# A change to a kernel

A Trainium2 kernel in raw Bass. Each change is traced through the code before it is run; then its result is given, and at the end why.

## The inputs

From the reference program:

~~~python
D_MODEL = 2048
BATCH = 1
SEQ = 128
DEPTH = 1
DEC_BATCH = 1
DEC_SEQ = 512
PAST_LEN = 128
GRID_W = 64
A_HEADS = 16
A_KV_HEADS = 4
A_GROUP = A_HEADS // A_KV_HEADS
A_HEAD_DIM = 64
A_WIDTH = A_HEADS * A_HEAD_DIM
A_KV_WIDTH = A_KV_HEADS * A_HEAD_DIM
WINDOW = 128
BLOCK = 128
ROPE_BASE = 10000.0
M_HEADS = 4
M_HEAD_DIM = 256
M_WIDTH = M_HEADS * M_HEAD_DIM
M_CHUNK = 64
EPS = 1e-6
NEG_INF = -1e30
SPLITS = (A_WIDTH, A_KV_WIDTH, A_KV_WIDTH, A_WIDTH,
          M_WIDTH, M_WIDTH, M_WIDTH, M_WIDTH, M_WIDTH, 4 * M_HEADS,
          D_MODEL, D_MODEL)
IN_WIDTH = sum(SPLITS)
kernel_name = 'hybrid_mlstm_swa_diffusion_step'
_drawn_inputs = setup_inputs
def setup_inputs(seed: int = 0) -> dict:
    key = jax.random.key(seed)
    ks = jax.random.split(key, 20)
    f32 = jnp.float32
    def nrm(k, shape, scale=1.0):
        return jax.random.normal(k, shape, f32) * scale
    H = M_HEADS
    forget_bias = jnp.linspace(3.0, 6.0, H, dtype=f32)
    zeros_h = jnp.zeros((H,), f32)
    b_gates = nrm(ks[13], (DEPTH, 4 * H), 0.01) + jnp.concatenate([zeros_h, forget_bias, zeros_h, forget_bias])[None, :]
    return {
        'x_prompt': nrm(ks[0], (BATCH, SEQ, D_MODEL)),
        'x_sample': nrm(ks[1], (DEC_BATCH, DEC_SEQ, D_MODEL)),
        'cache_k': nrm(ks[2], (DEC_BATCH, DEPTH, PAST_LEN, A_KV_HEADS, A_HEAD_DIM)),
        'cache_v': nrm(ks[3], (DEC_BATCH, DEPTH, PAST_LEN, A_KV_HEADS, A_HEAD_DIM)),
        'state_C': nrm(ks[4], (DEC_BATCH, DEPTH, 2, M_HEADS, M_HEAD_DIM, M_HEAD_DIM), 0.1),
        'state_n': nrm(ks[5], (DEC_BATCH, DEPTH, 2, M_HEADS, M_HEAD_DIM), 0.1),
        'state_m': nrm(ks[6], (DEC_BATCH, DEPTH, 2, M_HEADS)),
        'c': nrm(ks[7], (DEC_BATCH, D_MODEL)),
        'c_ctx': nrm(ks[8], (D_MODEL,)),
        'w_ada': nrm(ks[9], (DEPTH, D_MODEL, 3 * D_MODEL), 0.5 * D_MODEL ** -0.5),
        'b_ada': nrm(ks[10], (DEPTH, 3 * D_MODEL), 0.02),
        'norm_pre_w': 1.0 + nrm(ks[11], (DEPTH, D_MODEL), 0.02),
        'norm_post_w': 1.0 + nrm(ks[12], (DEPTH, D_MODEL), 0.02),
        'w_in': nrm(ks[14], (DEPTH, D_MODEL, IN_WIDTH), D_MODEL ** -0.5),
        'b_gates': b_gates,
        'mlstm_norm_w': 1.0 + nrm(ks[15], (DEPTH, M_WIDTH), 0.02),
        'attn_sink': nrm(ks[16], (DEPTH, A_HEADS), 0.5),
        'w_proj_a': nrm(ks[17], (DEPTH, M_WIDTH, D_MODEL), M_WIDTH ** -0.5),
        'w_proj_b': nrm(ks[18], (DEPTH, A_WIDTH, D_MODEL), A_WIDTH ** -0.5),
        'w_out': nrm(ks[19], (DEPTH, D_MODEL, D_MODEL), D_MODEL ** -0.5),
    }
def setup_inputs(seed=0):
    import zlib
    import numpy as np
    out = dict(_drawn_inputs(seed))
    spreads = {}
    factors = {'state_n': 4.036,
     'state_m': 2.704,
     'norm_post_w': 24.817,
     'mlstm_norm_w': 24.791,
     'attn_sink': 33.924,
     'cache_k': 5.813,
     'cache_v': 4.86}
    for name, (base, spread) in spreads.items():
        noise = np.random.default_rng([zlib.crc32(name.encode()), seed]).standard_normal(out[name].shape)
        drawn = base * np.exp(spread * noise) if base else spread * noise
        out[name] = __import__('jax').numpy.asarray(drawn.astype(out[name].dtype))
    for name, factor in factors.items():
        out[name] = (out[name] * factor).astype(out[name].dtype)
    return out
~~~

## The kernel

This version passes the check below. Parts that the changes do not touch are left out, as marked.

~~~python
from contextlib import ExitStack
import numpy as np
import concourse.bass as bass
from concourse import mybir
F32 = mybir.dt.float32
F32R = mybir.dt.float32r
ALU = mybir.AluOpType
ACT = mybir.ActivationFunctionType
AX_X = mybir.AxisListType.X
P = 128
D = 2048
KT = D // P
LAT, CTX = 512, 128
TOK = LAT + CTX
HALF_TOK = TOK // 2
NB = LAT // P
A_HEADS, KV_HEADS, HD = 16, 4, 64
M_HEADS, MD = 4, 256
EPS = 1e-6
# ... lines 20 to 22 left out
COL_M = 2560
COL_SCAN = 7680
COL_MERGE = 7696
RB_K, RB_V, RB_Z = 8, 10, 12
# ... lines 27 to 42 stand in the diff
        t[:, C_BAND + 512 * i:C_BAND + 512 * i + P] = lo
        t[:, C_BAND + 512 * i + 256:C_BAND + 512 * i + 384] = hi
    pos = np.arange(LAT)
    freq = np.float32(10000.0) ** (-np.arange(16, dtype=np.float32) / np.float32(16))
    for d in range(P):
        at = (pos // 64 if d % 64 < 32 else pos % 64).astype(np.float32)
# ... lines 49 to 52 left out
class Chain:
    def __init__(self, eng, sem):
        self.eng, self.sem, self.n, self.i, self.per = eng, sem, 0, 0, 0
    def link(self, ins):
        ins.then_inc(self.sem, 1)
        self.n += 1
        self.eng.wait_ge(self.sem, self.n + self.per * self.i)
    def enter(self, i, per):
        self.start, self.i, self.per = self.n, i, per
# ... lines 62 to 65 left out
def hybrid_layer(nc, x_prompt, x_sample, cache_k, cache_v, state_C, state_n, state_m, c, c_ctx, w_ada, b_ada,
                 norm_pre_w, norm_post_w, w_in, b_gates, mlstm_norm_w, attn_sink, w_proj_a, w_proj_b, w_out,
                 constants, y_prompt, y_sample, new_k, new_v, new_C, new_n, new_m):
    proj = nc.dram_tensor("proj_dram", (RB_ALL * P, TOK), F32, kind="Internal").ap()
    rrow = nc.dram_tensor("rrow_dram", (2 * M_HEADS, TOK), F32, kind="Internal").ap()
    gsum = nc.dram_tensor("gsum_dram", (P, 2 * D), F32, kind="Internal").ap()
    w_in_v = w_in[0].rearrange("(k p) n -> p k n", p=P)
    w_ada_v = w_ada[0].rearrange("(k p) n -> p k n", p=P)
# ... lines 74 to 76 left out
    with ExitStack() as ctx:
        def sb(name, shape, dt=F32):
            return ctx.enter_context(nc.sbuf_tensor(name, shape, dt))
        def sem(name):
            return ctx.enter_context(nc.semaphore(name))
        bank = [ctx.enter_context(nc.psum_tensor(f"bank{i}", [P, 512], F32)) for i in range(8)]
        ab = bank[4:8]
        XH = sb("XH", [P, KT, TOK], F32R)
        XL = sb("XL", [P, KT, TOK], F32R)
        Y = sb("Y", [P, KT, TOK])
        RAW = sb("RAW", [P, 4, 1024])
# ... lines 88 to 98 stand in the diff
        COLS = sb("COLS", [P, 5, 100])
        COLH = sb("COLH", [P, 5, 4])
        M0B = sb("M0B", [P, 2, M_HEADS])
        M0H = sb("M0H", [P, 2])
        MNH = sb("MNH", [P, 2])
        ENM = sb("ENM", [P, 5, 2])
        DEN = sb("DEN", [P, 2])
        ZERO = sb("ZERO", [P, 8])
        HP = sb("HP", [P, 1])
# ... lines 108 to 113 stand in the diff
            cursor[0] += n
            assert cursor[0] <= 11500, cursor[0]
            v = WORK[:, at:at + n]
            return v.rearrange(shape, **kw) if shape else v
        GI, GF, GT, GB, GM = (work(TOK) for _ in range(5))
        BIAS = work(2)
# ... lines 120 to 129 stand in the diff
        band = [AC[:, C_BAND - C_PERM + 512 * i:C_BAND - C_PERM + 512 * (i + 1)] for i in range(3)]
        cos, sin = AC[:, C_COS - C_PERM:C_SIN - C_PERM], AC[:, C_SIN - C_PERM:C_END - C_PERM]
        QT = work(2 * TOK, "p (c t) -> p c t", c=2)
        ZT = work(2 * TOK, "p (c t) -> p c t", c=2)
# ... lines 134 to 180 left out
        SSQ = work(20, "p (b n) -> p b n", b=5)
        SQS = work(512)
        OR = Y[:, :, :].rearrange("p k t -> p (k t)").rearrange("p (b n) -> p b n", b=5)
        XT = OR
        rows_in, const_in, x_in, aconst_in = sem("rows_in"), sem("const_in"), sem("x_in"), sem("aconst_in")
# ... lines 186 to 198 stand in the diff
        scan_in, scan_t, scan_e, scan_ln, scan_rows, scan_stored = (
            sem(n) for n in ("scan_in", "scan_t", "scan_e", "scan_ln", "scan_rows", "scan_stored"))
        cols_psum, cols_done = sem("cols_psum"), sem("cols_done")
        pads_zero, att_in, prep_psum, roped, kv_out, kvo_ready, ez_done = (
            sem(n) for n in ("pads_zero", "att_in", "prep_psum", "roped", "kv_out", "kvo_ready", "ez_done"))
        s_psum, neg_max, probs, probs_t, probs_t_sb, o_psum, o_ready, ot_psum, yb_done = (
            sem(n) for n in ("s_psum", "neg_max", "probs", "probs_t", "probs_t_sb", "o_psum", "o_ready", "ot_psum",
                             "yb_done"))
        ones_col, ml_in, ml_gates_in, ml_vt, ml_vt_sb, ml_s, ml_pre, ml_decay, ml_p, ml_sp, ml_pp, ml_w, ml_qs, ml_kw = (
            sem(n) for n in ("ones_col", "ml_in", "ml_gates_in", "ml_vt", "ml_vt_sb", "ml_s", "ml_pre", "ml_decay", "ml_p",
# ... lines 209 to 214 left out
        sig_done, merged = sem("sig_done"), sem("merged")
        m_hi, m_lo, gw_psum, gw_done = sem("m_hi"), sem("m_lo"), sem("gw_psum"), sem("gw_done")
        o_copied, o_sq, o_ms, o_root, o_y, stored = (
            sem(n) for n in ("o_copied", "o_sq", "o_ms", "o_root", "o_y", "stored"))
        xr_in = [sem(f"xr_in{i}") for i in range(5)]
        act_chain, dve_chain, pool_chain = sem("act_chain"), sem("dve_chain"), sem("pool_chain")
        block = ctx.enter_context(nc.Block())
        @block.sync
        def _(sp):
            sp.dma_start(CK[:, :], constants[:, 0:C_PERM]).then_inc(const_in, 16)
# ... lines 225 to 242 stand in the diff
                sp.dma_start(RAW[:, slot, :].rearrange("p (k n) -> p k n", k=k), src).then_inc(raw_in[slot], 16)
            def in_tile(t, i, col):
                for x in range(2):
# ... lines 246 to 259 stand in the diff
                sp.dma_start(AR[:, q % 2, :].rearrange("p (k n) -> p k n", k=2),
# ... lines 261 to 273 stand in the diff
            sp.wait_ge(gada_used, 32)
# ... lines 275 to 280 stand in the diff
                sp.wait_ge(kv_out, 32 * g + 16)
                rows = proj[bass.ds(HD * g + RB_K * P, HD), :]
                for e in range(2):
                    sp.dma_start(KK[HD * e:HD * e + HD, P:P + LAT], rows[:, 0:LAT]).then_inc(att_in, 16)
                sp.dma_start(QT, proj[bass.ds(256 * g, 256), :].rearrange("(c p) t -> p c t", p=P)).then_inc(att_in, 16)
                for e in range(2):
                    sp.dma_start(KK[HD * e:HD * e + HD, 768:896], rows[:, LAT:TOK]).then_inc(att_in, 16)
                    sp.dma_start(CKG[:, HD * e:HD * e + HD], cache_k[0, 0, :, g, :]).then_inc(att_in, 16)
                sp.dma_start(VVT[0:HD, :], proj[bass.ds(HD * g + RB_V * P, HD), :]).then_inc(att_in, 16)
# ... lines 290 to 293 left out
            with sp.Fori(0, 4) as g:
                for k in range(L1_TILES):
                    col = COL_MERGE + P * k + 2 * P * g if k < 2 else COL_M + P * (k - 2) + 10 * P * g
# ... lines 297 to 344 left out
            for b in range(5):
                sp.wait_ge(o_y, b + 1)
                dst = y_sample[0, b * P:(b + 1) * P, :] if b < NB else y_prompt[0]
                sp.dma_start(dst, OR[:, b, :]).then_inc(stored, 16)
# ... lines 349 to 352 left out
        def _(pool):
            chain = Chain(pool, pool_chain)
            nc.gpsimd.memset(HP[:, :], -0.5).then_inc(mnull, 1)
# ... lines 356 to 374 stand in the diff
                at = 32 * (r // 8)
                pool.dma_start(BIAS[at:at + 4, col:col + 1],
                               b_gates[0, r:r + 4].rearrange("(p o) -> p o", o=1)).then_inc(scan_in, 16)
            for r in range(2):
                pool.dma_start(M0R[32 * r:32 * r + 4, :],
                               state_m[0, 0, r].rearrange("(p o) -> p o", o=1)).then_inc(scan_in, 16)
# ... lines 381 to 394 stand in the diff
                        end = TOK - 1 if r == 0 else LAT
                        pool.dma_start(rrow[4 * r:4 * r + 4, :], GF[at:at + 4, :]).then_inc(scan_stored, 16)
                        pool.dma_start(new_m[0, 0, r].rearrange("(p o) -> p o", o=1),
# ... lines 398 to 404 stand in the diff
            chain.link(nc.gpsimd.memset(KK[:, 0:P], 0.0))
            nc.gpsimd.memset(KK[:, P + LAT:2 * P + LAT], 0.0).then_inc(pads_zero, 1)
            with pool.Fori(0, KV_HEADS) as g:
# ... lines 408 to 443 left out
            for b in range(5):
                if b == 3:
                    pool.wait_ge(lo_done, 2 * T_END)
                src = x_sample[0, b * P:(b + 1) * P, :] if b < NB else x_prompt[0]
                pool.dma_start(XRB[b], src).then_inc(xr_in[b], 16)
            pool.wait_ge(o_ms, 1)
            nc.gpsimd.tensor_tensor(RSTD[:, :], SS[:, :], HP[:, 0:1].to_broadcast([P, 5]), ALU.pow).then_inc(o_root, 1)
        @block.scalar
# ... lines 452 to 464 stand in the diff
                                               bank[2 * (t % 2) + n][:, 0:HALF_TOK], ACT.Copy)
                ins.then_inc(out_ready, 1)
            chain = Chain(act, act_chain)
            def sigmoid(out, z):
                chain.link(nc.scalar.activation(out, z, ACT.Exp, scale=-1.0))
                chain.link(nc.scalar.activation(out, out, ACT.Ln, bias=1.0))
# ... lines 471 to 499 stand in the diff
                    nc.scalar.activation(GB[0:36, :], GB[0:36, :], ACT.Ln, bias=1.0).then_inc(scan_ln, 1)
            with act.Fori(0, 4) as ch:
                for k in range(4):
# ... lines 503 to 505 left out
            with act.Fori(0, KV_HEADS) as kv:
# ... lines 507 to 516 left out
                def copy_pt(u):
# ... lines 518 to 520 left out
                    lo, cols = (P, 512) if u < 2 else (0, 512) if u < 8 else (0, P)
# ... lines 522 to 538 left out
            with act.Fori(0, M_HEADS) as h:
                chain.enter(h, 4)
                def decays():
                    act.wait_ge(ml_pre, h + 1)
                    for r in range(2):
                        for i in range(NB):
                            lo = p_at(r, i, i)
# ... lines 546 to 589 left out
            def out_squares(n, nst):
                for b in range(5):
# ... lines 592 to 594 left out
                    nc.scalar.activation(SQS, bank[b][:, :], ACT.Square,
                                         accum_out=SSQ[:, b, bass.ds(n + nst, 1)]).then_inc(o_sq, 1)
# ... lines 597 to 609 left out
        def _(dve):
            chain = Chain(dve, dve_chain)
            V = nc.vector
            def lo(i, per, gs):
                dve.wait_ge(hi_done, per * i + (gs + 1))
                V.tensor_tensor(WL[:, gs % 2, :], RAW[:, gs % 4, :], WH[:, gs % 2, :].bitcast(F32),
                                ALU.subtract).then_inc(lo_done, 1)
            dve.wait_ge(silu_e, 1)
# ... lines 618 to 663 stand in the diff
                    chain.link(V.tensor_scalar(GI[R, :], GI[R, :], BIAS[R, 0:1], None, ALU.add))
                    chain.link(V.tensor_scalar(GT[R, :], GF[R, :], BIAS[R, 1:2], None, ALU.add))
                    V.scalar_tensor_tensor(GB[R, :], GT[R, :], -1.0, GT[R, :], ALU.mult, ALU.min).then_inc(scan_t, 1)
                    dve.wait_ge(scan_ln, 1)
                    chain.link(V.scalar_tensor_tensor(GT[R, :], GT[R, :], 0.0, GB[R, :], ALU.min, ALU.subtract))
                    for r in range(2):
                        at = slice(32 * r, 32 * r + 4)
                        for c0, c1 in ((0, LAT), (LAT, TOK)):
                            cs = slice(c0, c1) if r == 0 else slice(c1 - 1, c0 - 1 if c0 else None, -1)
                            first = M0R[at, :] if c0 == 0 else 0.0
                            V.tensor_tensor_scan(GB[at, cs], GT[at, cs], GT[at, cs], 0.0, ALU.add, ALU.bypass)
                            chain.link(V.tensor_tensor_scan(GM[at, cs], GT[at, cs], GI[at, cs], first, ALU.add, ALU.max))
                    for r in range(2):
                        at = slice(32 * r, 32 * r + 4)
                        V.tensor_tensor(TA[at, :], GI[at, :], GB[at, :], ALU.subtract)
# ... lines 679 to 692 stand in the diff
                            acc = GACC[:, v, bass.ds(512 * ch, 512)]
                            at = 2 * q + k + 16 * v
                            ins = V.scalar_tensor_tensor(acc, AR[:, q % 2, 512 * k:512 * k + 512], VC[:, at:at + 1],
                                                         acc, ALU.mult, ALU.add)
                        if k == 0:
# ... lines 698 to 703 stand in the diff
                chain.enter(kv, PER_KV)
                def prepare():
                    dve.wait_ge(prep_psum, kv + 1)
# ... lines 707 to 899 left out
            def merge(i, u):
# ... lines 901 to 903 left out
                for gi in range(2):
                    for n in range(2):
                        cs = slice(n * HALF_TOK, (n + 1) * HALF_TOK)
# ... lines 907 to 921 left out
            def out_copy(n, nst):
                dve.wait_ge(w_used, 8 * n + (2 * T_OUT + 8 * nst + 8))
                for b in range(5):
                    cs = bass.ds(512 * n + 512 * nst, 512)
                    V.tensor_tensor(OR[:, b, cs], bank[b][:, :], GW[:, b // NB, cs], ALU.mult).then_inc(o_copied, 1)
            def gate_rows(j):
                dve.wait_ge(gw_psum, j + 1)
                cs = slice(512 * (j % 4), 512 * (j % 4) + 512)
# ... lines 930 to 948 left out
            for b in range(5):
                dve.wait_ge(xr_in[b], 16)
                V.scalar_tensor_tensor(OR[:, b, :], OR[:, b, :], RSTD[:, b:b + 1], XRB[b],
                                       ALU.mult, ALU.add).then_inc(o_y, 1)
        @block.tensor
        def _(pe):
            def transpose(out, in_, k=P):
                return pe.transpose(out, in_, ident[0:k, 0:k])
            pe.wait_ge(const_in, 16)
            pe.wait_ge(rows_in, 16 * 5)
# ... lines 959 to 999 stand in the diff
                for k in range(8):
                    if k_wait is not None:
                        pe.wait_ge(k_wait, k0 + k + 1)
                    for wi, (w, x) in enumerate(((wh, XH), (wh, XL), (wl, XH))):
                        for n in range(2):
                            ins = pe.matmul(banks[n][:, 0:HALF_TOK], w[:, k, :],
                                            x[:, k0 + k, n * HALF_TOK:(n + 1) * HALF_TOK],
# ... lines 1007 to 1032 stand in the diff
                def prepare():
                    pe.wait_ge(att_in, 11 * 16 * kv + 11 * 16)
                    pe.wait_ge(yb_done, 10 * kv + 1)
# ... lines 1036 to 1041 left out
                def scores(u):
# ... lines 1043 to 1049 left out
                    for e in range(2):
                        at = slice(HD * e, HD * e + HD)
# ... lines 1052 to 1218 left out
def kernel(**inputs):
# ... lines 1220 to 1223 left out
    for name in _INS:
        a = np.ascontiguousarray(inputs[name])
        arrays[f"in_{name}_dram"] = a
        args.append(nc.dram_tensor(f"in_{name}_dram", a.shape, mybir.dt.from_np(a.dtype), kind="ExternalInput").ap())
    arrays["constants_dram"] = shape_constants()
    args.append(nc.dram_tensor("constants_dram", (P, C_END), F32, kind="ExternalInput").ap())
    for i, shape in enumerate(_OUTS):
        args.append(nc.dram_tensor(f"out_{i}_dram", shape, F32, kind="ExternalOutput").ap())
# ... lines 1232 to 1234 left out
~~~

## The check

Each version is built for the chip and then run in the instruction-level simulator with its race detector on. The run must end, and the outputs must be finite and agree with the reference within bounds. A version can fail by a data race, a semaphore race, a deadlock, NaN or inf, wrong values, a read of memory that it has not written, or a refusal by the build. The simulator fills memory that was never written with NaN and refuses most reads of bytes that still belong to an earlier tile. The race detector takes semaphore waits and drains, with what follows from them, as order. Queue order serves between TensorE's matmuls and transposes, except in the row-tile case below; on another engine it does not order a compute instruction's write after an earlier compute instruction's read, whatever the distance. It also counts as data races, when nothing orders them, two engines on one PSUM bank and 32-partition quadrant, reads included; two matmuls from different row tiles of one tiling mode into one bank and quadrant; and two Pool instructions in which different Q7 cores both read or both write the same 16 partitions, the cores being counted from each operand's start partition. A wait on an engine's compute instruction covers its earlier compute instructions. Most reads of SBUF or PSUM bytes last written under another tensor's name are refused, padding included.

## Change 1, to the kernel above

~~~diff
--- before.py
+++ after.py
@@ -27,16 +27,33 @@
 RB_MQ, RB_MK, RB_MV, RB_MO, RB_MZ = 20, 28, 36, 44, 52
 RB_SCAN, RB_GA, RB_GB = 60, 61, 77
 RB_ALL = 93
-T_L0, T_L1, T_L2, T_MERGE, T_OUT, T_END = 5, 21, 69, 93, 109, 125
+T_L0, T_L1, T_L2, T_MERGE, T_OUT, T_END = 2, 18, 66, 90, 106, 122
 L1_TILES, L2_TILES = 12, 6
-ADA_USES = 16
-C_IDENT, C_TRIF, C_TRIB, C_PERM, C_BAND, C_COS, C_SIN, C_END = 0, 128, 256, 384, 512, 2048, 2560, 3072
+START_RAW, START_W = 6, 4
+START = []
+for _j in range(8):
+    START += [("ada", _j, _q) for _q in range(8)]
+    if _j >= 2:
+        START.append(("tiles", _j - 2, 0))
+START += [("tiles", 6, 0), ("tiles", 7, 0)]
+N_START = len(START)
+def start_at(kind, j, q=0):
+    return START.index((kind, j, q))
+def start_w(g):
+    return g % START_W if g < N_START - 2 else g - (N_START - 2)
+def start_w_free(g):
+    return max((p for p in range(g) if start_w(p) == start_w(g)), default=-1) + 1
+def start_raw_count(g):
+    return sum(16 if START[p][0] == "ada" else 32 for p in range(g % START_RAW, g + 1, START_RAW))
+WIDE_FREE = max(p for p in range(N_START) if start_w(p) >= 2) + 1
+C_IDENT, C_TRIF, C_TRIB, C_SEL, C_PERM, C_BAND, C_COS, C_SIN, C_END = 0, 128, 256, 384, 392, 520, 2056, 2568, 3080
 def shape_constants():
     t = np.zeros((P, C_END), np.float32)
     row, col = np.arange(P)[:, None], np.arange(P)[None, :]
     t[:, C_IDENT:C_IDENT + P] = row == col
     t[:, C_TRIF:C_TRIF + P] = np.where(row <= col, 0.0, NEG)
     t[:, C_TRIB:C_TRIB + P] = np.where(row >= col, 0.0, NEG)
+    t[0:4, C_SEL:C_SEL + 2] = np.array([[1, 0], [0, 1], [1, 0], [0, 1]], np.float32)
     t[:, C_PERM:C_PERM + P] = np.where(col % 32 < 16, -1.0 * (row == col + 16), 1.0 * (row == col - 16))
     left, right, full = np.where(col >= row, 0.0, NEG), np.where(col <= row, 0.0, NEG), np.full((P, P), NEG)
     for i, (lo, hi) in enumerate(((full, right), (left, right), (left, full))):
@@ -88,11 +105,12 @@
         WH = sb("WH", [P, 2, 1024], F32R)
         WL = sb("WL", [P, 2, 1024], F32R)
         OUTS = sb("OUTS", [P, 2, TOK])
-        CK = sb("CK", [P, 384])
+        CK = sb("CK", [P, C_PERM])
         ROWS = sb("ROWS", [88, P])
         VC = sb("VC", [P, 88])
         MODS = sb("MODS", [P, 32, 2])
         SCL = sb("SCL", [P, KT, 2])
+        CS = sb("CS", [P, KT, 4], F32R)
         ONES = sb("ONES", [P, P])
         SS = sb("SS", [P, 5])
         RSTD = sb("RSTD", [P, 5])
@@ -108,6 +126,7 @@
         WORK = sb("WORK", [P, 11500])
         ident = CK[:, 0:P]
         tri = [CK[:, P:2 * P], CK[:, 2 * P:3 * P]]
+        sel = CK[0:4, C_SEL:C_SEL + 2]
         cursor = [0]
         def work(n, shape=None, **kw):
             at = cursor[0]
@@ -120,10 +139,17 @@
         M0R = work(1)
         TA = work(TOK)
         AR = work(2048, "p (s n) -> p s n", s=2)
-        SQ = AR.rearrange("p s n -> p (s n)")
-        MR = work(1024, "p (u n) -> p u n", u=2)
+        MR = work(512)
+        SCN = work(TOK)
         cursor[0] = 11500 - 2 * D
         GACC = work(2 * D, "p (v n) -> p v n", v=2)
+        SQ = GACC[:, 0, :]
+        XTG = WORK[:, 0:4 * TOK].rearrange("p (k t) -> p k t", k=4)
+        start_raw = [RAW[:, s, :] for s in range(4)] + [AR[:, s, :] for s in range(2)]
+        wide_h = XH[:, 12:16, :].rearrange("p k t -> p (k t)")
+        wide_l = XL[:, 12:16, :].rearrange("p k t -> p (k t)")
+        start_wh = [WH[:, 0, :], WH[:, 1, :], wide_h[:, 0:1024], wide_h[:, 1024:2048]]
+        start_wl = [WL[:, 0, :], WL[:, 1, :], wide_l[:, 0:1024], wide_l[:, 1024:2048]]
         cursor[0] = 0
         AC = work(C_END - C_PERM)
         perm = AC[:, 0:P]
@@ -186,13 +212,18 @@
         m0_in, mnull = sem("m0_in"), sem("mnull")
         raw_in = [sem(f"raw_in{i}") for i in range(4)]
         gada_in = [sem(f"gada_in{i}") for i in range(2)]
-        mr_zero = sem("mr_zero")
-        silu_e, silu_done, rows_t, vc_done = sem("silu_e"), sem("silu_done"), sem("rows_t"), sem("vc_done")
-        ada_used, ada_row, ada_t, ada_out = sem("ada_used"), sem("ada_row"), sem("ada_t"), sem("ada_out")
+        start_in = [sem(f"start_in{i}") for i in range(START_RAW)]
+        start_hi, start_lo, start_used = sem("start_hi"), sem("start_lo"), sem("start_used")
+        tiles_done, tiles_out, tiles_spilled, scan_spilled = (
+            sem(n) for n in ("tiles_done", "tiles_out", "tiles_spilled", "scan_spilled"))
+        silu_e, silu_done, rows_t, vc_done, cs_done = (
+            sem(n) for n in ("silu_e", "silu_done", "rows_t", "vc_done", "cs_done"))
+        ada_row, ada_t, ada_out = sem("ada_row"), sem("ada_t"), sem("ada_out")
         gada_used, gacc_init, gacc_stored = sem("gada_used"), sem("gacc_init"), sem("gacc_stored")
         gacc_zero, gs_in, ones_set = sem("gacc_zero"), sem("gs_in"), sem("ones_set")
         sq_done, ms_done, rstd_done, xn_done = sem("sq_done"), sem("ms_done"), sem("rstd_done"), sem("xn_done")
-        scl_done, xt_psum, u_done, u_hi, u_lo = sem("scl_done"), sem("xt_psum"), sem("u_done"), sem("u_hi"), sem("u_lo")
+        scl_done, xt_psum, xt_out = sem("scl_done"), sem("xt_psum"), sem("xt_out")
+        u_done, u_hi, u_lo = sem("u_done"), sem("u_hi"), sem("u_lo")
         hi_done, lo_done, w_used = sem("hi_done"), sem("lo_done"), sem("w_used")
         out_ready = sem("out_ready")
         spilled = [sem(f"spilled{i}") for i in range(2)]
@@ -225,18 +256,27 @@
             for r0, src, n in ((0, c[0], 16), (16, c_ctx, 16), (32, norm_pre_w[0], 16), (48, b_ada[0, 0:4096], 32),
                                (80, mlstm_norm_w[0], 8)):
                 sp.dma_start(ROWS[r0:r0 + n, :], src.rearrange("(r p) -> r p", p=P)).then_inc(rows_in, 16)
-            def ada_chunk(ch):
-                for q in range(8):
-                    if not (isinstance(ch, int) and q < 4):
-                        sp.wait_ge(ada_used, 8 * ch + (q - 3))
-                    sp.dma_start(RAW[:, q % 4, :].rearrange("p (k n) -> p k n", k=2),
-                                 w_ada_v[:, 2 * q:2 * q + 2, bass.ds(512 * ch, 512)]).then_inc(raw_in[q % 4], 16)
-            ada_chunk(0)
+            def start_load(g):
+                kind, j, q = START[g]
+                s = g % START_RAW
+                if g >= START_RAW:
+                    sp.wait_ge(start_lo, g - START_RAW + 1)
+                if kind == "ada":
+                    col = 512 * (j // 2) + D * (j % 2)
+                    sp.dma_start(start_raw[s].rearrange("p (k n) -> p k n", k=2),
+                                 w_ada_v[:, 2 * q:2 * q + 2, col:col + 512]).then_inc(start_in[s], 16)
+                else:
+                    dst = start_raw[s][:, 0:768].rearrange("p (k n) -> p k n", k=2)
+                    sp.dma_start(dst[:, :, 0:256], w_in_v[:, 2 * j:2 * j + 2, 0:256]).then_inc(start_in[s], 16)
+                    sp.dma_start(dst[:, :, 256:384], w_in_v[:, 2 * j:2 * j + 2, COL_SCAN:COL_SCAN + P])\
+                        .then_inc(start_in[s], 16)
+            for g in range(4):
+                start_load(g)
             for b in range(5):
                 src = x_sample[0, b * P:(b + 1) * P, :] if b < NB else x_prompt[0]
                 sp.dma_start(XT[:, b, :], src).then_inc(x_in, 16)
-            with sp.Fori(1, 8) as ch:
-                ada_chunk(ch)
+            for g in range(4, N_START):
+                start_load(g)
             def w_half(g_base, g, slot, src, k=8):
                 if g_base is not None:
                     sp.wait_ge(lo_done, g_base)
@@ -246,14 +286,13 @@
                     g = 2 * t + x
                     slot = g % 4
                     if isinstance(i, int) and g + i < 4:
-                        sp.wait_ge(ada_used, 64 + g - 3)
+                        sp.wait_ge(start_lo, max(p for p in range(N_START) if p % START_RAW == slot) + 1)
                         lo = None
                     else:
                         lo = 2 * i + (g - 3)
                     w_half(lo, g, slot, w_in_v[:, 8 * x:8 * x + 8, bass.ds(col, P)])
-            in_tile(0, 0, COL_SCAN)
-            for t in range(1, T_L0):
-                in_tile(t, 0, P * (t - 1))
+            for t in range(T_L0):
+                in_tile(t, 0, P * (t + 2))
             def gada_half(ch, q):
                 if not (isinstance(ch, int) and q < 2):
                     sp.wait_ge(gada_used, 8 * ch + (q - 1))
@@ -261,13 +300,13 @@
                              w_ada_v[:, 2 * q:2 * q + 2, bass.ds(512 * ch + 4096, 512)]).then_inc(gada_in[q % 2], 16)
             def l0_body(ch):
                 for k in range(4):
-                    in_tile(T_L0 + k, 4 * ch, 512 * ch + P * (T_L0 - 1 + k))
+                    in_tile(T_L0 + k, 4 * ch, 512 * ch + P * (4 + k))
                     gada_half(ch, 2 * k)
                     gada_half(ch, 2 * k + 1)
-            sp.wait_ge(sq_done, 5)
+            sp.wait_ge(start_lo, N_START)
             l0_body(0)
             sp.wait_ge(scan_stored, 16 * 4)
-            sp.wait_ge(cols_done, 1)
+            sp.wait_ge(scan_rows, 1)
             sp.dma_start(AC, constants[:, C_PERM:C_END]).then_inc(aconst_in, 16)
             with sp.Fori(1, 4) as ch:
                 l0_body(ch)
@@ -275,6 +314,8 @@
             sp.dma_start(gsum, GACC.rearrange("p v n -> p (v n)")).then_inc(gacc_stored, 16)
             def attention_loads(g):
                 sp.wait_ge(gacc_stored, 16)
+                sp.wait_ge(cols_done, 1)
+                sp.wait_ge(tiles_spilled, 16 * 2)
                 sp.wait_ge(spilled[0], 16 * ((T_L1 + 1) // 2))
                 sp.wait_ge(spilled[1], 16 * (T_L1 // 2))
                 sp.wait_ge(yb_done, 10 * g + 1)
@@ -356,19 +397,12 @@
             for n, (s, used) in enumerate(((yb_done, 1), (kv_out, 16), (ml_ya, 1), (ml_state_out, 16),
                                            (merged, 1), (o_sq, 1))):
                 nc.gpsimd.memset(ZERO[:, n:n + 1], 0.0).then_inc(s, used)
-            nc.gpsimd.memset(MR, 0.0).then_inc(mr_zero, 1)
             pool.dma_start(M0B[:, :, :].rearrange("p r h -> p (r h)"),
                            state_m[0, 0].rearrange("r h -> (r h)").partition_broadcast(P)).then_inc(m0_in, 16)
             def spill(t, i, row):
                 pool.wait_ge(out_ready, i + (t + 1))
                 pool.dma_start(proj[bass.ds(row * P, P), :], OUTS[:, t % 2, :]).then_inc(spilled[t % 2], 16)
             nc.gpsimd.memset(ONES[:, :], 1.0).then_inc(ones_set, 1)
-            nc.gpsimd.memset(GACC, 0.0).then_inc(gacc_zero, 1)
-            pool.wait_ge(gacc_zero, 1)
-            for v in range(2):
-                pool.dma_start(GACC[0:1, v, :], b_ada[0:1, 4096:6144]).then_inc(gacc_init, 16)
-            for a in (GI, GF, TA):
-                chain.link(nc.gpsimd.memset(a[0:100, :], 0.0))
             chain.link(nc.gpsimd.memset(BIAS[0:36, :], 0.0))
             chain.link(nc.gpsimd.memset(M0R[0:36, :], 0.0))
             for r, tile, col in ((0, GI, 0), (4, GF, 1), (8, GI, 0), (12, GF, 1)):
@@ -381,14 +415,26 @@
             pool.wait_ge(mnull, 1)
             pool.wait_ge(ms_done, 1)
             nc.gpsimd.tensor_tensor(RSTD[:, :], SS[:, :], HP[:, 0:1].to_broadcast([P, 5]), ALU.pow).then_inc(rstd_done, 1)
-            spill(0, 0, RB_SCAN)
-            pool.wait_ge(spilled[0], 16)
+            pool.wait_ge(sq_done, 5)
+            nc.gpsimd.memset(GACC, 0.0).then_inc(gacc_zero, 1)
+            pool.wait_ge(gacc_zero, 1)
+            for v in range(2):
+                pool.dma_start(GACC[0:1, v, :], b_ada[0:1, 4096:6144]).then_inc(gacc_init, 16)
+            pool.wait_ge(u_lo, KT)
+            for a in (GI, GF, TA):
+                chain.link(nc.gpsimd.memset(a[0:100, :], 0.0))
+            for i in range(2):
+                pool.wait_ge(tiles_out, i + 1)
+                pool.dma_start(proj[i * P:(i + 1) * P, :], OUTS[:, i, :]).then_inc(tiles_spilled, 16)
+            pool.wait_ge(tiles_out, 3)
+            pool.dma_start(proj[RB_SCAN * P:RB_SCAN * P + 16, :], SCN[0:16, :]).then_inc(scan_spilled, 16)
+            pool.wait_ge(scan_spilled, 16)
             for r, tile in ((0, GI), (4, GF), (8, GI), (12, GF)):
                 at = 32 * (r // 8)
                 pool.dma_start(tile[at:at + 4, :], proj[RB_SCAN * P + r:RB_SCAN * P + r + 4, :]).then_inc(scan_in, 16)
-            for t in range(1, T_L0):
-                spill(t, 0, t - 1)
-                if t == 2:
+            for t in range(T_L0):
+                spill(t, 0, t + 2)
+                if t == 0:
                     pool.wait_ge(scan_rows, 1)
                     for r in range(2):
                         at = 32 * r
@@ -398,7 +444,7 @@
                                        GM[at:at + 4, end:end + 1]).then_inc(scan_stored, 16)
             with pool.Fori(0, 4) as ch:
                 for k in range(4):
-                    spill(T_L0 + k, 4 * ch, 4 * ch + (T_L0 - 1 + k))
+                    spill(T_L0 + k, 4 * ch, 4 * ch + (4 + k))
             pool.wait_ge(gacc_stored, 16)
             pool.wait_ge(scan_stored, 16 * 4)
             pool.wait_ge(cols_done, 1)
@@ -452,13 +498,20 @@
         def _(act):
             def hi(i, per, gs):
                 slot = gs % 4
-                act.wait_ge(raw_in[slot], 4 * per * i + 16 * (ADA_USES + gs // 4 + 1))
-                if not (isinstance(i, int) and gs < 2):
+                act.wait_ge(raw_in[slot], 4 * per * i + 16 * (gs // 4 + 1))
+                if isinstance(i, int) and per * i + gs < 2:
+                    if gs == 0:
+                        act.wait_ge(start_used, N_START - 1)
+                    else:
+                        act.wait_ge(tiles_done, 3)
+                else:
                     act.wait_ge(w_used, per * i + (gs - 1))
                 nc.scalar.activation(WH[:, gs % 2, :], RAW[:, slot, :], ACT.Copy).then_inc(hi_done, 1)
             def evac(i, t):
                 act.wait_ge(w_used, 2 * i + (2 * t + 2))
-                if not (isinstance(i, int) and t + i < 2):
+                if isinstance(i, int) and t + i < 2:
+                    act.wait_ge(tiles_spilled, 16 * (t + 1))
+                else:
                     act.wait_ge(spilled[t % 2], 8 * i + 16 * (t // 2))
                 for n in range(2):
                     ins = nc.scalar.activation(OUTS[:, t % 2, n * HALF_TOK:(n + 1) * HALF_TOK],
@@ -471,29 +524,66 @@
                 return nc.scalar.activation(out, out, ACT.Exp, scale=-1.0)
             act.wait_ge(rows_in, 16 * 5)
             nc.scalar.activation(OUTS[0:32, 0, 0:P], ROWS[0:32, :], ACT.Sigmoid).then_inc(silu_e, 1)
-            for b in range(5):
-                act.wait_ge(x_in, 16 * 5)
-                if b:
-                    act.wait_ge(sq_done, b)
-                nc.scalar.activation(SQ, XT[:, b, :], ACT.Square, accum_out=SS[:, b:b + 1]).then_inc(sq_done, 1)
-            act.wait_ge(scl_done, 1)
-            for k in range(KT):
-                act.wait_ge(xt_psum, k + 1)
-                if k >= 2:
-                    act.wait_ge(u_lo, k - 1)
-                nc.scalar.activation(OUTS[:, k % 2, 0:LAT], bank[2 * (k % 2)][:, :], ACT.Identity,
+            def start_hi_part(g):
+                kind, j, q = START[g]
+                s, n = g % START_RAW, 1024 if kind == "ada" else 768
+                act.wait_ge(start_in[s], start_raw_count(g))
+                if start_w_free(g):
+                    act.wait_ge(start_used, start_w_free(g))
+                nc.scalar.activation(start_wh[start_w(g)][:, 0:n], start_raw[s][:, 0:n], ACT.Copy).then_inc(start_hi, 1)
+            def transposed_x(c, f):
+                act.wait_ge(xt_psum, 5 * c + f + 1)
+                if c:
+                    act.wait_ge(u_lo, 4 * c)
+                if f < 4:
+                    ins = nc.scalar.activation(XTG[:, f, 0:LAT], bank[7][:, :], ACT.Copy)
+                else:
+                    ins = nc.scalar.activation(XTG[:, :, LAT:TOK], bank[7][:, :].rearrange("p (k t) -> p k t", k=4), ACT.Copy)
+                ins.then_inc(xt_out, 1)
+            def modulate(c, i):
+                k = 4 * c + i
+                act.wait_ge(scl_done, c + 1)
+                act.wait_ge(xt_out, 5 * c + 5)
+                nc.scalar.activation(XTG[:, i, 0:LAT], XTG[:, i, 0:LAT], ACT.Identity,
                                      bias=MODS[:, k, 0:1], scale=SCL[:, k, 0:1])
-                nc.scalar.activation(OUTS[:, k % 2, LAT:TOK], bank[2 * (k % 2) + 1][:, 0:CTX], ACT.Identity,
+                nc.scalar.activation(XTG[:, i, LAT:TOK], XTG[:, i, LAT:TOK], ACT.Identity,
                                      bias=MODS[:, k, 1:2], scale=SCL[:, k, 1:2]).then_inc(u_done, 1)
-                if k == 8:
-                    hi(0, 0, 0)
-            act.wait_ge(u_lo, KT)
+            def tiles_evac(i):
+                act.wait_ge(tiles_done, i + 1)
+                for n in range(2):
+                    cs = slice(n * HALF_TOK, (n + 1) * HALF_TOK)
+                    out, rows = (OUTS[:, i, cs], slice(0, P)) if i < 2 else (SCN[0:16, cs], slice(0, 16))
+                    ins = nc.scalar.activation(out, bank[2 * i + n][rows, 0:HALF_TOK], ACT.Copy)
+                ins.then_inc(tiles_out, 1)
+            for g in range(N_START):
+                kind, j, q = START[g]
+                if g == 4:
+                    for b in range(5):
+                        act.wait_ge(x_in, 16 * 5)
+                        if b:
+                            act.wait_ge(sq_done, b)
+                        nc.scalar.activation(SQ, XT[:, b, :], ACT.Square, accum_out=SS[:, b:b + 1]).then_inc(sq_done, 1)
+                if g == N_START - 1:
+                    for i in range(4):
+                        modulate(3, i)
+                start_hi_part(g)
+                for c in range(4):
+                    for f in range(5):
+                        if g == start_at("ada", 2 * c + 1, 2 + f) + 2:
+                            transposed_x(c, f)
+                    for i in range(4):
+                        if c < 3 and g == start_at("ada", 2 * c + 2, 4 + i):
+                            modulate(c, i)
+            hi(0, 0, 0)
+            tiles_evac(0)
+            tiles_evac(1)
             hi(0, 0, 1)
+            tiles_evac(2)
             for t in range(1, T_L0):
                 hi(0, 0, 2 * t)
                 evac(0, t - 1)
                 hi(0, 0, 2 * t + 1)
-                if t == 2:
+                if t == 1:
                     act.wait_ge(scan_t, 1)
                     nc.scalar.activation(GB[0:36, :], GB[0:36, :], ACT.Exp).then_inc(scan_e, 1)
                     act.wait_ge(scan_e, 1)
@@ -618,46 +708,73 @@
             V.tensor_tensor(ROWS[0:32, :], ROWS[0:32, :], OUTS[0:32, 0, 0:P], ALU.mult).then_inc(silu_done, 1)
             dve.wait_ge(rows_t, 1)
             V.tensor_copy(VC[:, :], bank[7][:, 0:88]).then_inc(vc_done, 1)
-            dve.wait_ge(sq_done, 5)
-            V.tensor_scalar(SS[:, :], SS[:, :], 1.0 / D, EPS, ALU.mult, ALU.add).then_inc(ms_done, 1)
-            dve.wait_ge(rstd_done, 1)
-            for b in range(5):
-                V.tensor_scalar(XT[:, b, :], XT[:, b, :], RSTD[:, b:b + 1], None, ALU.mult).then_inc(xn_done, 1)
-            def mod_row(i, u):
-                dve.wait_ge(ada_used, 16 * i + 8 * (u + 1))
-                V.tensor_copy(MR[0:2, u, :], bank[4 + u][0:2, :]).then_inc(ada_row, 1)
-            def mod_columns(i, c):
-                dve.wait_ge(ada_t, 2 * i + (c + 1))
-                V.tensor_copy(MODS[:, bass.ds(8 * i + 4 * c, 4), :],
-                              bank[6 + c % 2][:, :].rearrange("p (n v) -> p n v", v=P)[:, :, 0:2]).then_inc(ada_out, 1)
-            dve.wait_ge(mr_zero, 1)
-            mod_row(0, 0)
-            mod_row(0, 1)
-            mod_columns(0, 0)
-            with dve.Fori(1, 4) as i:
-                for u in range(2):
-                    mod_row(i, u)
-                    mod_columns(i, u - 1)
-            mod_columns(0, 7)
-            dve.wait_ge(ada_out, 8)
+            dve.wait_ge(vc_done, 1)
             for v in range(2):
-                ins = V.tensor_tensor(MODS[:, 0:32, v], MODS[:, 0:32, v], VC[:, 48:80], ALU.add)
+                ins = V.tensor_copy(CS[:, :, v], VC[:, 16 * v:16 * v + 16])
             chain.link(ins)
             for v in range(2):
-                ins = V.scalar_tensor_tensor(SCL[:, :, v], MODS[:, 16:32, v], 1.0, VC[:, 32:48], ALU.add, ALU.mult)
-            ins.then_inc(scl_done, 1)
-            for k in range(KT):
+                ins = V.tensor_tensor(CS[:, :, 2 + v], VC[:, 16 * v:16 * v + 16], CS[:, :, v].bitcast(F32), ALU.subtract)
+            ins.then_inc(cs_done, 1)
+            def start_lo_part(g):
+                n = 1024 if START[g][0] == "ada" else 768
+                dve.wait_ge(start_hi, g + 1)
+                V.tensor_tensor(start_wl[start_w(g)][:, 0:n], start_raw[g % START_RAW][:, 0:n],
+                                start_wh[start_w(g)][:, 0:n].bitcast(F32), ALU.subtract).then_inc(start_lo, 1)
+            def mod_row(j):
+                dve.wait_ge(start_used, start_at("ada", j, 7) + 1)
+                if j:
+                    dve.wait_ge(ada_t, j)
+                V.tensor_copy(MR[0:4, :], bank[6][0:4, :]).then_inc(ada_row, 1)
+            def mod_columns(j):
+                c = j // 2
+                at = 4 * c + 16 * (j % 2)
+                dve.wait_ge(ada_t, j + 1)
+                for v in range(2):
+                    ins = V.tensor_tensor(MODS[:, at:at + 4, v],
+                                          bank[7][:, 0:8].rearrange("p (n v) -> p n v", v=2)[:, :, v],
+                                          VC[:, 48 + at:52 + at], ALU.add)
+                ins.then_inc(ada_out, 1)
+                if j % 2:
+                    dve.wait_ge(ada_out, j + 1)
+                    for v in range(2):
+                        ins = V.scalar_tensor_tensor(SCL[:, 4 * c:4 * c + 4, v], MODS[:, at:at + 4, v], 1.0,
+                                                     VC[:, 32 + 4 * c:36 + 4 * c], ALU.add, ALU.mult)
+                    ins.then_inc(scl_done, 1)
+            def split_u(k):
                 dve.wait_ge(u_done, k + 1)
-                V.tensor_copy(XH[:, k, :], OUTS[:, k % 2, :]).then_inc(u_hi, 1)
+                if k >= 12:
+                    dve.wait_ge(start_used, WIDE_FREE)
+                V.tensor_copy(XH[:, k, :], XTG[:, k % 4, :]).then_inc(u_hi, 1)
                 dve.wait_ge(u_hi, k + 1)
-                V.tensor_tensor(XL[:, k, :], OUTS[:, k % 2, :], XH[:, k, :].bitcast(F32), ALU.subtract).then_inc(u_lo, 1)
-                if k == 9:
-                    lo(0, 0, 0)
+                V.tensor_tensor(XL[:, k, :], XTG[:, k % 4, :], XH[:, k, :].bitcast(F32), ALU.subtract).then_inc(u_lo, 1)
+            for g in range(N_START):
+                if g == 4:
+                    dve.wait_ge(sq_done, 5)
+                    V.tensor_scalar(SS[:, :], SS[:, :], 1.0 / D, EPS, ALU.mult, ALU.add).then_inc(ms_done, 1)
+                if g == 5:
+                    dve.wait_ge(rstd_done, 1)
+                    for b in range(5):
+                        V.tensor_scalar(XT[:, b, :], XT[:, b, :], RSTD[:, b:b + 1], None, ALU.mult).then_inc(xn_done, 1)
+                if g == N_START - 1:
+                    mod_row(7)
+                    mod_columns(7)
+                    for k in range(12, KT):
+                        split_u(k)
+                start_lo_part(g)
+                for j in range(8):
+                    if j < 7 and g == start_at("ada", j, 7) + 1:
+                        mod_row(j)
+                    if j < 7 and g == start_at("ada", j + 1, 3):
+                        mod_columns(j)
+                for k in range(12):
+                    if g == start_at("ada", 2 * (k // 4) + 2, 4 + k % 4) + 1:
+                        split_u(k)
+            lo(0, 0, 0)
             lo(0, 0, 1)
             for t in range(1, T_L0):
                 for x in range(2):
                     lo(0, 0, 2 * t + x)
-                if t == 2:
+                if t == 1:
                     R = slice(0, 36)
                     dve.wait_ge(scan_in, 16 * 10)
                     dve.wait_ge(pool_chain, 5)
@@ -679,14 +796,15 @@
                         V.tensor_scalar(TA[64 + 32 * r:68 + 32 * r, :], GM[at, :], -1.0, None, ALU.mult)
                         ins = V.tensor_tensor(GF[at, :], GB[at, :], GM[at, :], ALU.subtract)
                     ins.then_inc(scan_rows, 1)
-                if t == 4:
-                    dve.wait_ge(cols_psum, 1)
-                    V.tensor_copy(COLS[:, :, :], ab[0][:, 0:500].rearrange("p (b c) -> p b c", b=5)).then_inc(cols_done, 1)
             dve.wait_ge(gacc_init, 32)
-            with dve.Fori(0, 4) as ch:
+            def gate_chunk(ch):
                 chain.enter(ch, PER_GATE)
                 for q in range(8):
                     lo(ch, 8, 2 * T_L0 + q)
+                    if isinstance(ch, int) and q == 2:
+                        dve.wait_ge(cols_psum, 1)
+                        V.tensor_copy(COLS[:, :, :], ab[0][:, 0:500].rearrange("p (b c) -> p b c", b=5))\
+                            .then_inc(cols_done, 1)
                     dve.wait_ge(gada_in[q % 2], 64 * ch + 16 * (q // 2 + 1))
                     for k in range(2):
                         for v in range(2):
@@ -698,6 +816,10 @@
                             chain.link(ins)
                     ins.then_inc(gada_used, 1)
                     dve.wait_ge(gada_used, 8 * ch + (q + 1))
+            gate_chunk(0)
+            chain.n = chain.start
+            with dve.Fori(1, 4) as ch:
+                gate_chunk(ch)
                 chain.leave(4)
             dve.wait_ge(aconst_in, 16)
             with dve.Fori(0, KV_HEADS) as kv:
@@ -959,41 +1081,65 @@
             pe.wait_ge(silu_done, 1)
             transpose(bank[7][:, 0:88], ROWS[:, :], 88).then_inc(rows_t, 1)
             pe.wait_ge(vc_done, 1)
-            def mod_columns(i, c, first):
-                pe.wait_ge(ada_row, 2 * i + (c + 1))
-                if not first:
-                    pe.wait_ge(ada_out, 2 * i + (c - 1))
+            def mod_columns(j):
+                pe.wait_ge(ada_row, j + 1)
+                if j % 2:
+                    pe.wait_ge(xt_out, 5 * (j // 2) + 5)
+                elif j:
+                    pe.wait_ge(ada_out, j)
                 for n in range(4):
-                    ins = transpose(bank[6 + c % 2][:, n * P:(n + 1) * P], MR[:, c % 2, n * P:(n + 1) * P])
+                    ins = pe.matmul(bank[7][:, 2 * n:2 * n + 2], MR[0:4, n * P:(n + 1) * P], sel, start=True, stop=True)
                 ins.then_inc(ada_t, 1)
-            def mod_chunk(i, u, first):
-                if not first:
-                    pe.wait_ge(ada_row, 2 * i + (u - 1))
-                for q in range(8):
-                    pe.wait_ge(raw_in[q % 4], 64 * i + 16 * (2 * u + q // 4 + 1))
-                    wv = RAW[:, q % 4, :].rearrange("p (k n) -> p k n", k=2)
-                    for k in range(2):
-                        kt = 2 * q + k
-                        ins = pe.matmul(bank[4 + u][0:2, :], VC[:, kt:kt + 17:16], wv[:, k, :],
-                                        start=(kt == 0), stop=(kt == KT - 1))
-                    ins.then_inc(ada_used, 1)
-                    if q == 1 and not (first and u == 0):
-                        mod_columns(i, u - 1, first)
-            for u in range(2):
-                mod_chunk(0, u, True)
-            with pe.Fori(1, 4) as i:
-                for u in range(2):
-                    mod_chunk(i, u, False)
-            mod_columns(0, 7, False)
-            pe.wait_ge(xn_done, 5)
-            for k in range(KT):
-                if k >= 2:
-                    pe.wait_ge(u_done, k - 1)
-                for b in range(5):
-                    out = bank[2 * (k % 2)][:, b * P:(b + 1) * P] if b < NB else bank[2 * (k % 2) + 1][:, 0:P]
-                    ins = transpose(out, XT[:, b, k * P:(k + 1) * P])
+            def transposed_x(c, f):
+                if f == 0:
+                    pe.wait_ge(ada_out, 2 * c + 1)
+                else:
+                    pe.wait_ge(xt_out, 5 * c + f)
+                pe.wait_ge(xn_done, 5)
+                for i in range(4):
+                    b, k = (i, 4 * c + f) if f < 4 else (NB, 4 * c + i)
+                    ins = transpose(bank[7][:, i * P:(i + 1) * P], XT[:, b, k * P:(k + 1) * P])
                 ins.then_inc(xt_psum, 1)
-            pe.wait_ge(u_done, KT)
+            def mod_piece(g, j, q):
+                if q == 0 and j:
+                    pe.wait_ge(ada_row, j)
+                pe.wait_ge(start_lo, g + 1)
+                for k in range(2):
+                    kt = 2 * q + k
+                    for wi, w in enumerate((start_wh[start_w(g)], start_wl[start_w(g)])):
+                        ins = pe.matmul(bank[6][0:4, :], CS[:, kt, :], w[:, 512 * k:512 * k + 512],
+                                        start=(kt == 0 and wi == 0), stop=(kt == KT - 1 and wi == 1))
+                ins.then_inc(start_used, 1)
+            def start_tiles(g, m):
+                pe.wait_ge(start_lo, g + 1)
+                wh, wl = start_wh[start_w(g)], start_wl[start_w(g)]
+                for k in range(2):
+                    kt = 2 * m + k
+                    if m == 5 and k == 1:
+                        mod_columns(7)
+                    pe.wait_ge(u_lo, kt + 1)
+                    for i in range(3):
+                        cs = slice(384 * k + P * i, 384 * k + P * i + P)
+                        for wi, (w, x) in enumerate(((wh, XH), (wh, XL), (wl, XH))):
+                            for n in range(2):
+                                ins = pe.matmul(bank[2 * i + n][:, 0:HALF_TOK], w[:, cs],
+                                                x[:, kt, n * HALF_TOK:(n + 1) * HALF_TOK],
+                                                start=(kt == 0 and wi == 0), stop=(kt == KT - 1 and wi == 2))
+                        if kt == KT - 1:
+                            ins.then_inc(tiles_done, 1)
+                if kt < KT - 1:
+                    ins.then_inc(start_used, 1)
+            pe.wait_ge(cs_done, 1)
+            for g in range(N_START):
+                kind, j, q = START[g]
+                if kind == "ada":
+                    mod_piece(g, j, q)
+                    if q == 1 and j:
+                        mod_columns(j - 1)
+                    if j % 2 and 2 <= q < 7:
+                        transposed_x(j // 2, q - 2)
+                else:
+                    start_tiles(g, j)
             def product(banks, wslot, k0, kk, first, last, k_wait=None):
                 wh = WH[:, wslot, :].rearrange("p (k n) -> p k n", k=8)
                 wl = WL[:, wslot, :].rearrange("p (k n) -> p k n", k=8)
@@ -1007,26 +1153,30 @@
                                             start=(first and k == 0 and wi == 0), stop=(last and k == 7 and wi == 2))
                 return ins
             def half(i2, i, t, x, k_wait=None):
-                if x == 0 and not (isinstance(i, int) and t + i < 2):
-                    pe.wait_ge(out_ready, i + (t - 1))
+                if x == 0:
+                    if isinstance(i, int) and t + i < 2:
+                        pe.wait_ge(tiles_out, i + t + 1)
+                    else:
+                        pe.wait_ge(out_ready, i + (t - 1))
                 pe.wait_ge(lo_done, i2 + (2 * t + x + 1))
                 ins = product(bank[2 * (t % 2):2 * (t % 2) + 2], x, 8 * x, 8, x == 0, x == 1, k_wait)
                 ins.then_inc(w_used, 1)
-            for x in range(2):
-                half(0, 0, 0, x, u_lo)
-            for t in range(1, T_L0):
+            for t in range(T_L0):
                 for x in range(2):
-                    if t == 4 and x == 0:
-                        pe.wait_ge(scan_rows, 1)
-                        for b in range(5):
-                            ins = transpose(ab[0][:, 100 * b:100 * b + 100], TA[0:100, b * P:(b + 1) * P], 100)
-                        ins.then_inc(cols_psum, 1)
                     half(0, 0, t, x)
-            pe.wait_ge(cols_done, 1)
-            with pe.Fori(0, 4) as ch:
+            def l0_chunk(ch):
                 for k in range(4):
                     for x in range(2):
+                        if isinstance(ch, int) and k == 1 and x == 0:
+                            pe.wait_ge(scan_rows, 1)
+                            for b in range(5):
+                                ins = transpose(ab[0][:, 100 * b:100 * b + 100], TA[0:100, b * P:(b + 1) * P], 100)
+                            ins.then_inc(cols_psum, 1)
                         half(8 * ch, 4 * ch, T_L0 + k, x)
+            l0_chunk(0)
+            with pe.Fori(1, 4) as ch:
+                l0_chunk(ch)
+            pe.wait_ge(cols_done, 1)
             pe.wait_ge(aconst_in, 16)
             pe.wait_ge(pads_zero, 1)
             with pe.Fori(0, KV_HEADS) as kv:
~~~

### Trace

1. Hunks in order.
- Constants: T_L0 goes from 5 to 2 and later T values drop by 3; the START schedule and C_SEL are new.
- Buffers: CS (F32R), CK widened, `sel`, MR shrunk, SCN added, SQ moved to GACC, XTG over WORK[0:2560], wide slots in XH/XL[:, 12:16].
- Semaphores: start_in, start_hi, start_lo, start_used, tiles_done, tiles_out, tiles_spilled, scan_spilled, cs_done and xt_out.
- SP: `start_load`, fewer `in_tile`, new waits.
- Pool: memsets moved, three tile spills.
- ACT: start splits, transposed x, modulate, `tiles_evac`, changed `hi`/`evac`.
- DVE: start splits, mod rows/columns, `split_u`, `gate_chunk`.
- PE: split ada products, `start_tiles`, moved transposes.

2. Schedule numbers. ada j=0 is g 0..7, j=1 8..15, j=2 16..23, tiles 0 at 24, ada 3 at 25..32, tiles 1 at 33, and so on; ada 7 is 61..68, and tiles 5, 6, 7 are 69, 70, 71. N_START is 72. W slots are g%4, except 70→0 and 71→1. `start_w_free(70)`=69 and `start_w_free(71)`=70. WIDE_FREE = 67+1 = 68. These are consistent with one start_used per piece through g=70.

3. The last piece adds no start_used (`if kt < KT - 1`), so the total is 71. `hi(0,0,0)` waits 71, covering WH slot 0 (g=70). `hi(0,0,1)` waits `tiles_done, 3`, covering slot 1 (g=71). Closed by those two waits.

4. Do loads overwrite a raw slot early? `start_load(g)` waits start_lo g-5, so DVE (and ACT through start_hi) has read it. `start_raw_count` sums every increment of the slot, 16 or 32, so the two DMAs of a tiles piece are waited in full. `in_tile` slots 0..3 wait start_lo 67..70; gada_half into AR comes after start_lo 72. The raw slots hold.

5. WORK: five buffers of 640 end at 3200, BIAS 3202, M0R 3203, TA 3843, AR 5891, MR 6403, SCN 7043; GACC begins at 7404. XTG covers GI, GF, GT and GB. Pool clears GI/GF only after `pool.wait_ge(u_lo, KT)`, and DVE writes GT/GB after scan_in 160, which follows that. The GACC memset waits sq_done 5, so SQ is finished. No overlap is left unordered.

6. Bank 7: mod_columns(0) follows vc_done; transposed_x(c,0) waits ada_out 2c+1; later f waits xt_out 5c+f; odd mod_columns waits xt_out 5c+5; even waits ada_out j. Bank 6: q=0 waits ada_row j. MR: mod_row waits ada_t j. Each reuse is ordered after the reader.

7. Could the engines lock at the end? PE at g=69, k=1 runs mod_columns(7), needing ada_row 8 and xt_out 20. DVE mod_row(7) stands before start_lo_part(71), after start_lo 71; it needs start_used 69 (g=68). ACT emits transposed_x(3,4) at g=69, then start_hi(70) on start_used 69. u_lo 11 comes from split_u(10) at DVE g=59. Then scl_done 4, modulate(3), split 12..15 (start_used 68), start_lo 72. The chain advances.

8. A middle trip: PE tiles 0 (g=24) needs u_lo 1 and 2; split_u(0) and (1) stand at DVE g=21 and 22, after modulate(0,0..1) at ACT g=20 and 21, with scl_done 1 from DVE g=19. ada_t 2 comes from PE at g=17, after xt_out 5 at ACT g=16. Of PE's counts, ACT g=19 needs only start_used 16. Nothing circles.

9. Operands: mod_piece is CS [128,4] F32R by 512 F32R columns into one bank. mod_columns is MR[0:4, 128] by sel [4,2], both F32, from partition 0; sel adds the hi and lo rows. The Trainium skill allows one bank of 512 output columns. XH wide bytes are read under XH's name. CS rows are written hi, then lo after a chain link.

10. Tile evacuation. Banks 0..5 receive tiles 0..2. PE `half` waits tiles_out 1 for banks 0,1 and 2 for banks 2,3. Bank 4's reuse by the COLS transposes waits scan_rows, behind tiles_out 3. The banks are safe.

11. OUTS reuse. Pool issues:
`pool.wait_ge(tiles_out, i + 1)` and `pool.dma_start(proj[i * P:(i + 1) * P, :], OUTS[:, i, :]).then_inc(tiles_spilled, 16)` for i=0,1. No wait on tiles_spilled stands between them. ACT runs tiles_evac(0), tiles_evac(1), hi 1, tiles_evac(2), hi 2, then evac(0,0), whose wait is `act.wait_ge(tiles_spilled, 16 * (t + 1))`, i.e. 16.

12. Can the second DMA's increments help meet 16? Its precondition, tiles_out 2, is given by ACT before evac(0,0), so both DMAs may be in flight while ACT waits. The Trainium skill says a DMA increments its semaphore by one per engine, 16 in all, that engines finish independently, and that two in-flight DMAs sharing one semaphore let an intermediate threshold pass before the first has landed. Nothing on Pool or ACT separates them. So 16 of 32 may be made of mixed increments, and ACT then overwrites OUTS[:, 0] while DMA 0 may still read it. By contrast `spilled` is split by parity, and each new increment there follows a wait on the preceding one.

13. Does another wait on ACT cover DMA 0 before evac(0,0)? evac first waits w_used 2, from PE half(0,0,0,1), which needs tiles_out 1 and lo_done 2; neither depends on a spill. scan_spilled is not waited before it on ACT either: scan_t is met at t==1 after evac(0,0). The question stays open as a fault.

14. Remaining places. AC is loaded into WORK[0:2688] after scan_rows and scan_stored; TA at 3203 is outside it. Attention loads wait cols_done and tiles_spilled 32. gate_chunk(0) puts the COLS copy after lo of q=2, while PE does its transposes before half k=1, so no cycle. `chain.n = chain.start` restores the base, and the Fori from 1 continues at n + PER_GATE·i. raw_in starts from zero, matching the dropped ADA_USES. Spill parity counts use t//2, which holds for even T_L0.

15. Weighing: arithmetic, banks, space and progress all close. The fault is the wait for 16 on tiles_spilled with two unordered 16-increments in flight, present by construction. A semaphore race is forecast, with the data race on OUTS[:, 0] as its consequence. The remaining doubt is whether the detector takes two DMAs of one queue as ordered.

Verdict before the run: it fails with a semaphore race (chance of passing: 24 in 100).

### Result

The version failed with a semaphore race.

~~~text
SemaphoreRace: Activation (I-1791) waits for semaphore $123 tiles_spilled >= 16, which can be met by Pool (I-1023) (incremented it to 16) and also by Pool (I-1025) (incremented it to 32): on hardware the wait may pass after either.
~~~

## Trying a fix

Steps 11 to 13 found this fault. Pool (I-1023) and Pool (I-1025) are the two OUTS spills, and Activation (I-1791) is evac(0, 0), waiting for 16 of tiles_spilled's 32. The wait must count both spills; a wait for the full total does so.

~~~diff
--- before.py
+++ after.py
@@ -511,5 +511,5 @@
                 act.wait_ge(w_used, 2 * i + (2 * t + 2))
                 if isinstance(i, int) and t + i < 2:
-                    act.wait_ge(tiles_spilled, 16 * (t + 1))
+                    act.wait_ge(tiles_spilled, 16 * 2)
                 else:
                     act.wait_ge(spilled[t % 2], 8 * i + 16 * (t // 2))
~~~

Only the two OUTS spills increment tiles_spilled, so 32 is its final value and no partial mixture can meet it. Both spills need only tiles_out 2, which ACT gives before evac(0, 0), so no cycle arises. The other shared DMA counters printed here are waited to their totals, or each new increment follows the wait that counts the previous ones. The risk left is a second fault that this one hid in the large new start section. Chance of passing: 80 in 100.

The patched version passed the check.

The pass confirms that the early wait for 16 was the fault; the patched version was not run on a chip. The patch cures it with more order than needed: `evac(0, 0)` now also waits for the spill of `OUTS[:, 1, :]`, which gives up that overlap. "The wait must count both spills" is false, since one semaphore per spill would serve. "Both spills need only tiles_out 2" is false too: Pool first passes `pool.wait_ge(u_lo, KT)`, which PE's last piece also needs, so no cycle follows. No other place to mend shows.

## Why change 1 failed

For a wait for at least a count, an increment that it did not count is safe when ordered after the wait, or after the increments that the wait counted. The second spill's were ordered after neither. The Trainium skill's page on DMA gives the reason: engines finish independently, so two DMAs in flight can fill one count between them.

Before the change, the first two evacuations waited for no spill, and later ones waited on `spilled[t % 2]`, split by parity.

A chip is exposed too. By that rule, ACT could overwrite `OUTS[:, 0, ...]` while the first spill still reads it, and wrong rows would reach `proj` (not run).

The trace in hindsight. The forecast was right. Steps 11 and 12 decided it, and step 13 supports them, since `w_used` 2 rests on `tiles_out` 1 and `lo_done` 2, neither of which needs a spill. The recount agrees: N_START 72, `start_w_free(70)` 69, WIDE_FREE 68, `AC` 2688 columns against `TA` at 3203. The result settles step 15's doubt: for this wait for 16, the checker does not take the increments of these two DMAs of Pool's queue as ordered. The trace's clearances of banks, raw slots and progress agree with the patched version's pass.

To carry over. When a change puts two DMAs on one semaphore, check whether any wait for less than their full sum can be reached while both are in flight; if it can, wait for the full sum, give each in-flight buffer its own semaphore, as `spilled[t % 2]` already had, or issue the second DMA only after a wait that counts the first.
